# A change to a kernel

A Trainium2 kernel in raw Bass. Each change is traced through the code before it is run; then its result is given, and at the end why.

## The inputs

From the reference program:

~~~python
D_MODEL = 1024
BATCH = 1
SEQ = 512
DEPTH = 2
GRID_W = 64
CTX_LEN = 256
N_MIXERS = 2
N_RWKV = (DEPTH + N_MIXERS - 1) // N_MIXERS
N_MLA = DEPTH // N_MIXERS
NORM_EPS = 1e-6
RWKV_HEAD = 64
RWKV_HEADS = D_MODEL // RWKV_HEAD
DECAY_LORA = 64
ICLR_LORA = 64
GN_EPS = 64e-5
N_DIR = 2
MLA_HEADS = 16
QK_NOPE = 64
QK_ROPE = 32
V_HEAD = 64
Q_LORA = 384
KV_LORA = 256
MLA_GATE = MLA_HEADS * V_HEAD
MLA_IN = Q_LORA + KV_LORA + QK_ROPE + MLA_GATE
ROPE_THETA = 10000.0
Q_BLOCK = 128
HEAD_DIM = 64
BLK = 128
WINDOW = 128
EPS = 1e-6
NEG = -1e30
N_HEADS_A = 8
N_KV_A = 2
GROUP_A = N_HEADS_A // N_KV_A
N_HEADS_B = 8
N_KV_B = 2
GROUP_B = N_HEADS_B // N_KV_B
QA_W = N_HEADS_A * HEAD_DIM
KVA_W = N_KV_A * HEAD_DIM
QB_W = N_HEADS_B * HEAD_DIM
KVB_W = N_KV_B * HEAD_DIM
IN_AB = QA_W + 2 * KVA_W + QB_W + 2 * KVB_W
AB_SPLITS = (QA_W, QA_W + KVA_W, QA_W + 2 * KVA_W, QA_W + 2 * KVA_W + QB_W, QA_W + 2 * KVA_W + QB_W + KVB_W)
MIX_AB = QA_W + QB_W
N_HEADS_C = 8
N_GROUPS = 4
def setup_inputs(seed=0):
    out = dict(first_inputs(seed))
    for name, value in second_inputs(seed + 1).items():
        if name != "x":
            out[name + "_2"] = value
    return out
def setup_inputs(seed=0):
    import zlib
    import numpy as np
    out = dict(_drawn_inputs(seed))
    spreads = {}
    factors = {'norm_g': 2.991,
     'rwkv_w1': 6.669,
     'rwkv_w2': 5.363,
     'rwkv_a0': 5.872,
     'rwkv_k_a': 2.826,
     'rwkv_lnx_g': 4.849,
     'rwkv_lnx_b': 8.0,
     'mla_q_norm_g': 8.0,
     'mla_kv_norm_g': 8.0,
     'b_mod_2': 3.394,
     'norm_mix_2': 5.014,
     'qn_a_2': 8.0,
     'kn_a_2': 8.0,
     'sink_a_2': 8.0,
     'qn_b_2': 8.0,
     'kn_b_2': 8.0,
     'qn_c_2': 7.024,
     'kn_c_2': 7.927,
     'subln_c_2': 4.755,
     'b_group_2': 8.0,
     'b_expert_2': 5.936}
    for name, (base, spread) in spreads.items():
        noise = np.random.default_rng([zlib.crc32(name.encode()), seed]).standard_normal(out[name].shape)
        drawn = base * np.exp(spread * noise) if base else spread * noise
        out[name] = __import__('jax').numpy.asarray(drawn.astype(out[name].dtype))
    for name, factor in factors.items():
        out[name] = (out[name] * factor).astype(out[name].dtype)
    return out
~~~

## The kernel

This version passes the check below. Parts that the changes do not touch are left out, as marked.

~~~python
import math
import numpy as np
import concourse.bass as bass
from concourse import mybir
F32 = mybir.dt.float32
U32 = mybir.dt.uint32
ALU = mybir.AluOpType
ACT = mybir.ActivationFunctionType
AX = mybir.AxisListType
D = 1024
TX = 512
TC = 256
T = TX + TC
KT = 8
CH = 64
# ... lines 16 to 21 stand in the diff
        a = np.asarray(a, np.float32)
        full = np.zeros((128, a.shape[1]), np.float32)
        full[:a.shape[0]] = a
        cols[name] = (sum(p.shape[1] for p in parts), a.shape[1])
# ... lines 26 to 48 left out
    put("over", np.tile(96.0 * (31 - np.arange(32))[None, :], (128, 1)))
# ... lines 50 to 80 left out
    return cols, np.concatenate(parts, axis=1)
CC, CONSTS = const_table()
CTOT = CONSTS.shape[1]
class Sems:
    KEPT = ("w_landed",)
    def __init__(self, nc):
        self.nc, self.had = nc, {}
# ... lines 88 to 95 left out
class Steps:
    def __init__(self, sem, *rounds):
        self.sem = sem
        self.rounds = [{n: i for i, n in enumerate(r)} for r in rounds]
        self.base = [sum(len(r) for r in rounds[:i]) for i in range(len(rounds) + 1)]
# ... lines 101 to 103 left out
class Plan:
    def __init__(self, nc, arena, ps, I, out, scr, prm):
        self.nc, self.I, self.out, self.scr, self.prm = nc, I, out, scr, prm
        self.s = Sems(nc)
        self.arena, self.ps = arena, ps
        self.top = 0
        self.where = {}
        self.landed = {}
        self.X = self.take(KT, T)
        self.slots = [self.take(SLOT) for _ in range(2)]
        self.PRM = self.take(sum(n for _, n in prm.values()))
        self.base = ("ident", "ones", "bd", "eps", "fold")
        self.place(*self.base)
        self.MODS = [self.take(24, 2), self.take(24, 2), self.take(48, 2), self.take(48, 2)]
        self.cv = self.take(KT, 32)
        self.carried = arena[:, ARENA - T:ARENA]
    def take(self, *shape):
        n = int(np.prod(shape))
        ap = self.arena[:, self.top:self.top + n]
        self.top += n
        assert self.top <= ARENA, self.top
        if len(shape) == 1:
            return ap
        names = "abcd"[:len(shape)]
        return ap.rearrange(f"p ({' '.join(names)}) -> p {' '.join(names)}", **dict(zip(names, shape)))
# ... lines 129 to 139 left out
    def land(self, slot):
        name = f"w_landed{slot}"
        self.landed[name] = self.landed.get(name, 0) + 16
        return self.s[name], self.landed[name]
def kview(slot, kt, n):
    return slot[:, 0:kt * n].rearrange("p (k n) -> p k n", k=kt)
def kchunk(w, n0, n):
    return w.rearrange("(k p) n -> p k n", p=128)[:, :, n0:n0 + n]
# ... lines 148 to 168 left out
def root(K, act, sem, done, dst, src, scale):
    act.activation(dst, src, ACT.Ln, scale=scale, bias=K.C("eps")[:, 0:1]).then_inc(sem, 1)
    act.wait_ge(sem, done + 1)
    act.activation(dst, dst, ACT.Exp, scale=-0.5).then_inc(sem, 1)
class Sums:
    def __init__(self, K, name, SQ, rstd, n):
        self.K, self.SQ, self.rstd, self.n = K, SQ, rstd, n
        self.segs = SEGS if n == T else ((0, TX),)
        s = K.s
        self.sq, self.summed, self.rooted = s[f"{name}_sq"], s[f"{name}_summed"], s[f"{name}_rooted"]
        self.parts = KT
# ... lines 180 to 184 left out
    def pe_sum(self, pe, k):
        K, SQ = self.K, self.SQ[k % len(self.SQ)]
# ... lines 187 to 194 left out
class TokenSums(Sums):
    def __init__(self, K, name, SQ, rstd):
        super().__init__(K, name, SQ, rstd, T)
        self.parts = T // 128
# ... lines 199 to 203 left out
        K, (b, c) = self.K, divmod(t, 3)
        pe.wait_ge(self.sq, t + 1)
        mm(pe, K.ps[:, b, 128 * c:128 * c + 128], [(K.C("ones"), self.SQ[t % 2][:, k, :]) for k in range(KT)]).then_inc(self.summed, 1)
class Norm:
    def __init__(self, K, name, H, rstd, GS, g, MOD, sh, sc, sums=None, n=T):
        self.K, self.H, self.rstd, self.GS, self.sums = K, H, rstd, GS, sums
        self.g, self.MOD, self.sh, self.sc = g, MOD, sh, sc
        s = K.s
        self.gain, self.scaled, self.made = s[f"{name}_gain"], s[f"{name}_scaled"], s[f"{name}_made"]
        self.streams = ((0, 0, TX), (1, TX, TC)) if n == T else ((0, 0, TX),)
        self.ready = KT * len(self.streams)
# ... lines 215 to 218 left out
    def dve_gains(self, dve):
        GS, MOD = self.GS, self.MOD
# ... lines 221 to 248 left out
class OutProj:
    def __init__(self, K, name, w, O, MOD, gate, streams, free, first=2):
        self.K, self.w, self.O, self.MOD, self.gate, self.streams = K, w, O, MOD, gate, streams
        self.done, self.added = K.s[f"{name}_out_mm"], K.s[f"{name}_out_added"]
        self.free, self.first, self.banks = free, first, 8 - first
        self.wt = [K.land(i) for i in range(2)]
        self.total = 8 * len(streams)
# ... lines 256 to 259 left out
    def sp(self, sp):
        for c in range(2):
            sem, value = self.free[c]
            sp.wait_ge(sem, value)
            sp.dma_start(kview(self.K.slots[c], KT, 512), kchunk(self.w, c * 512, 512)).then_inc(self.wt[c][0], 16)
    def pe(self, pe, sums):
        K, i = self.K, 0
        for m in range(8):
# ... lines 268 to 271 left out
            for v, a, n in self.streams:
                if i >= self.banks:
                    pe.wait_ge(self.added, i - self.banks + 1)
                mm(pe, self.bank(i)[:, 0:n], [(w[:, k, j * 128:(j + 1) * 128], self.O[:, k, a:a + n]) for k in range(KT)]
                   ).then_inc(self.done, 1)
# ... lines 277 to 284 left out
    def dve(self, dve):
        K, i = self.K, 0
        for m in range(8):
            for v, a, n in self.streams:
                dve.wait_ge(self.done, i + 1)
# ... lines 290 to 292 left out
class Ahead:
    def __init__(self, K, srcs, free):
        self.K, self.srcs, self.free = K, srcs, free
        self.land = [K.land(i) for i in range(2)]
    def sp(self, sp):
        for i, (kt, n, src) in enumerate(self.srcs):
            sp.wait_ge(*self.free[i])
            sp.dma_start(kview(self.K.slots[i], kt, n), src).then_inc(self.land[i][0], 16)
REC_CONSTS = ("em0", "em1", "lm0", "lm1", "reset")
class RwkvIn:
    def __init__(self, K):
        self.K, self.s = K, K.s
        self.TW, self.TA = K.take(T), K.take(T)
        self.inner = K.top
        self.slots = [*K.slots, K.take(SLOT)]
# ... lines 308 to 320 left out
        self.land = [K.land(c % 3) for c in range(10)]
        self.used = [8 * (c + 1) for c in range(8)] + [66, 68]
    def over(self, e):
        s = self.s
        e.wait_ge(s["in_mm"], 68)
        e.wait_ge(s["in_evac"], 68)
        e.wait_ge(s["in_lerp"], 48)
    def sp(self, sp):
        K, s = self.K, self.s
# ... lines 330 to 335 left out
        for c in range(6):
            sp.dma_start(kview(self.modslots[c], KT, 512), kchunk(K.I["mod_w"][0], c * 512, 512)).then_inc(self.modland[c][0], 16)
        for c, (w, n0, n) in enumerate(self.chunks):
# ... lines 339 to 342 left out
            sp.dma_start(kview(self.slots[c % 3], KT, n), kchunk(w, n0, n)).then_inc(self.land[c][0], 16)
        for name in REC_CONSTS:
            sp.dma_start(K.where[name], K.const(name)).then_inc(s["rec_consts"], 16)
    def pe(self, pe):
        K, s = self.K, self.s
# ... lines 348 to 364 left out
        for c, (_, _, n) in enumerate(self.chunks):
            w = kview(self.slots[c % 3], KT, n)
            pe.wait_ge(*self.land[c])
# ... lines 368 to 377 left out
        K, s = self.K, self.s
# ... lines 379 to 405 left out
    def dve(self, dve):
        K, s = self.K, self.s
# ... lines 408 to 416 left out
        H, XX, LP = self.H, self.XX, self.LP
# ... lines 418 to 431 left out
    def pool(self, pool):
        K, s = self.K, self.s
        H, XX = self.H, self.XX
# ... lines 435 to 455 left out
class HeadPair:
    def __init__(self, K):
        self.R, self.K, self.V, self.kk = (K.take(T) for _ in range(4))
class OperandSet:
    def __init__(self, K):
        self.AR, self.EM, self.LM = (K.take(4, 2, 64) for _ in range(3))
        self.BKt = K.take(2, 4, 64)
        self.Vt = K.take(4, 64)
class Recurrence:
    BEHIND = 7
    FIRST, LAST = -34, 305
# ... lines 467 to 469 left out
    def __init__(self, K, into):
        self.K, self.s, self.into = K, K.s, into
        s = K.s
        self.TW, self.TA = into.TW, into.TA
        K.top = into.inner
# ... lines 475 to 487 left out
        self.SP, self.Us, self.Gs = ([K.take(64) for _ in range(2)] for _ in range(3))
# ... lines 489 to 565 left out
    def sp(self, sp):
        K, s = self.K, self.s
# ... lines 568 to 580 left out
        for r in range(24, 36):
            sp.dma_start(K.scr["yb"][r * 128:(r + 1) * 128].rearrange("p (c n) -> p c n", n=128),
                         K.const("zero")[:, 0:128].unsqueeze(1).broadcast_to([128, 8, 128])).then_inc(s["yb_zero"], 16)
# ... lines 584 to 611 left out
        K, s, i = self.K, self.s, 2 * w + d
        out, into = s[f"raw{d}_out"], s[f"raw{d}_in"]
# ... lines 614 to 625 left out
        K, s = self.K, self.s
# ... lines 627 to 644 left out
    def sp_mod(self, sp, c):
        w, _, n, _, _, _ = self.chunks[c]
        sp.dma_start(kview(self.K.slots[1], KT, 512), kchunk(w, n * 512, 512)).then_inc(self.modland[c][0], 16)
    def pe(self, pe):
        K, s = self.K, self.s
# ... lines 650 to 652 left out
        for t, d, u, b in self.beats():
# ... lines 654 to 670 left out
            if d == 1:
                self.pe_heads(pe, t)
                if due := self.mod_due(t):
# ... lines 674 to 678 left out
                    if step == 0:
                        pe.wait_ge(*self.modland[i])
                        mod_sums(pe, ps[:, 7, :], K.cv, kview(K.slots[1], KT, 512)).then_inc(s["mod_sums"], 1)
# ... lines 682 to 686 left out
        K, i = self.K, 2 * w + d
# ... lines 688 to 765 left out
        K, bd = self.K, self.K.C("bd")
# ... lines 767 to 792 left out
        K, s, ps = self.K, self.s, self.K.ps
# ... lines 794 to 855 left out
        K, s, ps = self.K, self.s, self.K.ps
# ... lines 857 to 893 left out
        K, s, ps = self.K, self.s, self.K.ps
# ... lines 895 to 925 left out
        K, c = self.K, (ci if d == 0 else 3 - ci)
# ... lines 927 to 952 left out
        K, inm, inv = self.K, self.inm[d], self.inv[d]
# ... lines 954 to 956 left out
    def dve_operands(self, dve, d, w, b):
        K, i, m = self.K, 2 * w + d, w // 3
# ... lines 959 to 965 left out
        if b == 0:
# ... lines 967 to 975 left out
            if d == 1:
                dve.tensor_tensor(c_, lw, c_, ALU.subtract).then_inc(up, 1)
                dve.wait_ge(up, opv.at(i, "rev"))
                dve.tensor_tensor(c4, c4, pc.unsqueeze(2).broadcast_to([128, 4, 64]), ALU.add).then_inc(up, 1)
# ... lines 980 to 1005 left out
        K, i = self.K, 2 * w + d
# ... lines 1007 to 1027 left out
    def dve_diag(self, dve, w, part):
# ... lines 1029 to 1037 left out
        for b in ((2, 4), (8,))[part]:
# ... lines 1039 to 1053 left out
            for k in range(n):
                out = corner[:, :, k, :] if b == 2 else corner[:, k, :, :]
                dve.tensor_reduce(out.unsqueeze(3), self.piece(W, b, k), AX.X, ALU.add).then_inc(dv.sem, 1)
# ... lines 1057 to 1061 left out
        K, s, ps = self.K, self.s, self.K.ps
# ... lines 1063 to 1103 left out
    def over(self, e):
        s = self.s
        e.wait_ge(self.tlv.sem, self.tlv.at(7, "out"))
        e.wait_ge(s["mod_added"], 30)
        e.wait_ge(s["yb_zero"], 192)
        e.wait_ge(s["o_stored0"], 64)
        e.wait_ge(s["o_stored1"], 64)
class RwkvOut:
    def __init__(self, K, into, rec):
        self.K, self.s, self.rec = K, K.s, rec
        K.top = into.inner
        self.O = K.take(KT, T)
        self.proj = OutProj(K, "rwkv", K.I["rwkv_w_out"], self.O, K.MODS[0], 16, ((0, 0, TX), (1, TX, TC)),
                            ((rec.opm.sem, 48), (K.s["mod_sums"], 30)))
    def sp(self, sp):
        self.proj.sp(sp)
        self.rec.over(sp)
        sp.dma_start(self.O, self.K.scr["rkvg"][4].rearrange("k p t -> p k t")).then_inc(self.s["o_landed"], 16)
# ... lines 1122 to 1129 left out
    def over(self, e):
        e.wait_ge(self.proj.added, self.proj.total)
class Heads:
    def __init__(self, K, name, jobs, width, scale, value_banks):
        self.K, self.jobs, self.scale, self.value_banks = K, jobs, scale, value_banks
        s = K.s
        self.P = [K.take(T) for _ in range(4)]
        self.PT = [K.take(6, 128) for _ in range(2)]
        self.small = [K.take(8) for _ in range(12)]
        self.width = width
        self.scored, self.turned, self.valued = s[f"{name}_scored"], s[f"{name}_turned"], s[f"{name}_valued"]
        self.max, self.expd, self.sums, self.out = s[f"{name}_max"], s[f"{name}_exp"], s[f"{name}_sums"], s[f"{name}_out"]
        self.pt0, self.pt1 = s[f"{name}_pt0"], s[f"{name}_pt1"]
        self.max_at, self.exp_at, self.sums_at = [0], [0], [0]
        for q, k, segs, masks, sink, v, kts, dst in jobs:
            copies = len(self.pieces(segs, masks)) if masks is not None else 0
            self.max_at.append(self.max_at[-1] + copies + (2 if sink is None else 3))
            self.exp_at.append(self.exp_at[-1] + (1 if sink is None else 2))
            self.sums_at.append(self.sums_at[-1] + (1 if sink is None else 2))
# ... lines 1149 to 1163 left out
        _, _, segs, masks, _, _, _, _ = self.jobs[n]
# ... lines 1165 to 1174 left out
        q, k, segs, _, _, _, _, _ = self.jobs[n]
# ... lines 1176 to 1181 left out
        K, P = self.K, self.P[n % 4]
# ... lines 1183 to 1188 left out
        _, _, _, _, _, v, kts, dst = self.jobs[n]
# ... lines 1190 to 1204 left out
        _, _, _, _, sink, _, _, _ = self.jobs[n]
        src, dst, _ = self.view(n)
# ... lines 1207 to 1214 left out
        _, _, segs, masks, sink, _, _, _ = self.jobs[n]
        src, _, _ = self.view(n)
# ... lines 1217 to 1282 left out
    def over(self, e):
        N = len(self.jobs)
        e.wait_ge(self.out, N)
        e.wait_ge(self.pt1, N)
        e.wait_ge(self.sums, self.sums_at[N])
class MlaIn:
    def __init__(self, K, before):
        self.K, self.s, self.before = K, K.s, before
        K.place("mC", "mS", "mP")
        self.GATE = K.take(KT, TX)
        self.QC, self.KC, self.KPE = K.take(3, TX), K.take(2, T), K.take(T)
        self.rstd, GS = K.take(T), K.take(KT, 2)
        self.inner = K.top
        self.slots = [*K.slots, K.take(SLOT), K.take(SLOT)]
        self.H = K.take(KT, T)
        self.sq, self.rk, self.kw = K.take(5, T), K.take(T), K.take(SLOT)
        self.sums = Sums(K, "mlan", [self.sq[:, k, :] for k in range(2)], self.rstd, T)
        self.norm = Norm(K, "mlan", self.H, self.rstd, GS, K.PR("norm_g1"), K.MODS[1], 0, 8, self.sums)
        self.chunks = [(0, 384), (384, 288), (672, 512), (1184, 512)]
        self.land = [K.land(i) for i in range(4)]
        self.land_qb = [K.land(i) for i in range(2)]
    def over(self, e):
        s = self.s
        e.wait_ge(s["mla_evac"], 17)
        e.wait_ge(s["mla_lat"], 8)
        e.wait_ge(s["mla_rope_pool"], 2)
        e.wait_ge(s["ctx2_landed"], 16)
    def sp(self, sp):
        K, s = self.K, self.s
        win = K.I["mla_w_in"]
        for c, (n0, n) in enumerate(self.chunks):
            if c < 2:
                sp.wait_ge(self.before.proj.done, 8 * (c + 1))
            else:
                self.before.over(sp)
            sp.dma_start(kview(self.slots[c], KT, n), kchunk(win, n0, n)).then_inc(self.land[c][0], 16)
# ... lines 1319 to 1323 left out
        for c in range(2):
            sp.wait_ge(s["mla_mm"], (3, 9)[c])
            sp.dma_start(kview(K.slots[c], 3, 768), kchunk(K.I["mla_w_qb"], 768 * c, 768)).then_inc(self.land_qb[c][0], 16)
# ... lines 1327 to 1337 left out
    def pe(self, pe):
        K, s, ps = self.K, self.s, self.K.ps
        groups = [(i, self.land[c] if i in (0, 3, 9, 13) else None, kview(self.slots[c], KT, self.chunks[c][1])[:, :, c0:c0 + cn], ps[0:cn, i % 5, 0:n], a, n)
                  for i, (c, c0, cn, a, n) in enumerate(self.groups())]
        for c in range(2):
            pe.wait_ge(*self.land[c])
        self.norm.pe_first(pe, [(out, w, a, n, s["mla_mm"]) for _, _, w, out, a, n in groups[0:5]])
        for i, land, w, out, a, n in groups[5:]:
            if land:
                pe.wait_ge(*land)
# ... lines 1348 to 1362 left out
        K, s, ps = self.K, self.s, self.K.ps
# ... lines 1364 to 1388 left out
        K, s, ps = self.K, self.s, self.K.ps
# ... lines 1390 to 1409 left out
        K, s = self.K, self.s
# ... lines 1411 to 1415 left out
class MlaHeads:
    def __init__(self, K, into):
        self.K, self.s, self.into = K, K.s, into
        K.top = into.inner
        self.VV, self.OT = K.take(6, D), K.take(4, D)
        self.Qs, self.Ks = [K.take(TX) for _ in range(2)], [K.take(T) for _ in range(2)]
        self.rt = K.take(TX)
        jobs = []
        for h in range(16):
            for qb in range(4):
                jobs.append((self.Qs[h % 2][0:96, qb * 128:(qb + 1) * 128], self.Ks[h % 2][0:96, :], SEGS, None, None,
                             self.VV[:, :, 64 * h:64 * h + 64], range(6), self.OT[:, qb, 64 * h:64 * h + 64]))
        self.heads = Heads(K, "mla", jobs, 64, 1.0 / math.sqrt(96), (6,))
        s = K.s
        self.mm, self.evac = s["mlah_mm"], s["mlah_evac"]
        self.O = None
# ... lines 1432 to 1439 left out
    def over(self, e):
        self.heads.over(e)
# ... lines 1442 to 1449 left out
        K, s, into, ps = self.K, self.s, self.into, self.K.ps
# ... lines 1451 to 1506 left out
        K, s, ps = self.K, self.s, self.K.ps
# ... lines 1508 to 1521 left out
        K, s = self.K, self.s
# ... lines 1523 to 1533 left out
class MlaOut:
    def __init__(self, K, into, heads):
        self.K, self.s, self.into, self.heads = K, K.s, into, heads
        self.O = K.take(KT, TX)
        self.proj = OutProj(K, "mla", K.I["mla_w_out"], self.O, K.MODS[1], 16, ((0, 0, TX),),
                            ((heads.mm, heads.mm_at(7, "q")), (heads.mm, heads.mm_at(15, "q"))), first=3)
# ... lines 1540 to 1542 left out
        K, s = self.K, self.s
# ... lines 1544 to 1552 left out
        K, s = self.K, self.s
# ... lines 1554 to 1560 left out
    def over(self, e):
        e.wait_ge(self.proj.added, self.proj.total)
class FinalNorm:
    def __init__(self, K, heads, before):
        self.K, self.s, self.heads, self.before = K, K.s, heads, before
        K.top = heads.into.inner
        self.CQ, self.SQ = K.take(KT, TC), [[K.take(TX) for _ in range(2)] for _ in range(2)]
        self.r, self.rr, self.ms = K.take(TX), K.take(TX), K.take(T)
    def pe_context(self, pe):
        K, s = self.K, self.s
# ... lines 1571 to 1573 left out
        K, s = self.K, self.s
# ... lines 1575 to 1578 left out
    def act(self, act):
        K, s = self.K, self.s
# ... lines 1581 to 1583 left out
        for k in range(KT):
            self.before.proj.wait_tile(act, k)
# ... lines 1586 to 1590 left out
        act.activation(self.r, K.ps[:, 0, :], ACT.Ln, scale=1.0 / D, bias=K.C("eps")[:, 0:1]).then_inc(rooted, 1)
# ... lines 1592 to 1597 left out
        K, s = self.K, self.s
# ... lines 1599 to 1605 left out
    def over(self, e):
        e.wait_ge(self.s["fin_vec"], 8)
        e.wait_ge(self.s["fin_rooted"], 5)
class Rope:
    def __init__(self, K, name, tiles, gains, units, tables):
        self.K, self.tiles, self.gains, self.units, self.tables = K, tiles, gains, units, tables
        self.tmp = [K.take(TX) for _ in range(2)]
        self.Z = [K.take(T) for _ in range(3)]
        self.R = [K.take(2, TX) for _ in range(2)]
        s = K.s
        self.sq, self.taken, self.summed, self.rooted = s[f"{name}_sq"], s[f"{name}_taken"], s[f"{name}_ssum"], s[f"{name}_sroot"]
        self.swapped = [s[f"{name}_swapped{i}"] for i in range(3)]
        self.cos, self.sin, self.added, self.scaled = s[f"{name}_cos"], s[f"{name}_sin"], s[f"{name}_added"], s[f"{name}_sscaled"]
        self.items = [(z, a, w) for z, tile in enumerate(tiles) for a, w in (SEGS if tile.shape[1] == T else ((0, TX),))]
# ... lines 1620 to 1643 left out
    def sp(self, sp, first=0, last=None):
# ... lines 1645 to 1652 left out
    def pool(self, pool):
        for z, tile in enumerate(self.tiles):
# ... lines 1655 to 1657 left out
            pool.tensor_tensor(tile, tile, self.tables[0][:, 0:tile.shape[1]], ALU.mult).then_inc(self.cos, 1)
    def dve_turn(self, dve, z):
        tile, Z = self.tiles[z], self.Z[z % 3][:, 0:self.tiles[z].shape[1]]
        dve.wait_ge(self.swapped[z % 3], 64 * (z // 3 + 1))
        dve.tensor_tensor(Z, Z, self.tables[1][:, 0:tile.shape[1]], ALU.mult).then_inc(self.sin, 1)
# ... lines 1663 to 1669 left out
        dve.tensor_tensor(rows, rows, self.R[u % 2][:, :, 0:w], ALU.mult).then_inc(self.scaled, 1)
    def over(self, e):
# ... lines 1672 to 1678 stand in the diff
        self.QK = [K.take(5, T) for _ in range(2)]
        self.VT = K.take(6, 2, 128)
        GS = K.take(KT, 2)
        self.inner = K.top
        tiles = [self.QK[h][:, m, :] for h in range(2) for m in range(5)]
        self.rope = Rope(K, "ab", tiles, [K.PR(("kn_" if m == 4 else "qn_") + "ab"[h])[:, 0:1] for h in range(2) for m in range(5)],
                         [t.rearrange("p (j n) -> p j n", j=2) for t in tiles], (K.C("aC"), K.C("aR")))
        self.slots = [*K.slots, K.take(SLOT), K.take(SLOT)]
        self.norm = Norm(K, "ab", K.take(KT, T), K.carried, GS, K.PR("norm_mix0"), K.MODS[2], 0, 8)
        self.land = [*ahead.land, K.land(2), K.land(3)]
    ITEMS, VALUES = 20, 12
    def sp(self, sp):
        K, s = self.K, self.s
        for c in range(2, 4):
            n = (512, 256)[c % 2]
            sp.dma_start(kview(self.slots[c], KT, n), kchunk(K.I["w_in_ab"], 768 * (c // 2) + 512 * (c % 2), n)).then_inc(self.land[c][0], 16)
# ... lines 1695 to 1697 left out
    def pe(self, pe):
        K, s, H, rope = self.K, self.s, self.norm.H, self.rope
# ... lines 1700 to 1703 left out
        pe.wait_ge(*self.land[0])
# ... lines 1705 to 1707 left out
        for i in range(4, self.ITEMS):
            _, a, n = rope.items[i]
            half, e = divmod(i, 10)
            if (half, e) in ((0, 8), (1, 0), (1, 8)):
                pe.wait_ge(*self.land[2 * half + e // 8])
# ... lines 1713 to 1728 left out
        K, s = self.K, self.s
# ... lines 1730 to 1760 left out
    def over(self, e):
        self.rope.over(e)
        e.wait_ge(self.s["ab_evac"], self.VALUES)
class AbHeads:
    SCALE = 64 ** -0.5
# ... lines 1766 to 1776 stand in the diff
        self.scored, self.turned, self.valued = s["abh_scored"], s["abh_turned"], s["abh_valued"]
        self.max, self.expd, self.normed, self.out = s["abh_max"], s["abh_exp"], s["abh_normed"], s["abh_out"]
        self.pt, self.sinks, self.sums = s["abh_pt"], s["abh_sinks"], s["abh_sums"]
        self.sink_at = [2 * sum(h == 0 for h, _, _ in self.rows[:n]) for n in range(self.N + 1)]
        self.sum_at = [sum(2 - h for h, _, _ in self.rows[:n]) for n in range(self.N + 1)]
# ... lines 1782 to 1785 left out
        half, _, qb = self.rows[n]
# ... lines 1787 to 1795 left out
        return sum(w for _, w in self.keys(n))
# ... lines 1797 to 1805 left out
        half, _, qb = self.rows[n]
        if half or qb >= 4:
            return []
        K, w = self.K, self.keys(n)[0][1]
# ... lines 1810 to 1827 left out
        K, into = self.K, self.into
# ... lines 1829 to 1858 left out
        half, m, _ = self.rows[n]
        pe.wait_ge(self.pt, 2 * n + 2)
        pe.wait_ge(self.expd, min(2 * n + 8, 2 * self.N))
        tiles, out = self.tiles(n), self.values_at(n)
# ... lines 1863 to 1879 left out
        K, ps = self.K, self.K.ps
# ... lines 1881 to 1902 left out
    def dve(self, dve):
        K = self.K
# ... lines 1905 to 1907 left out
        for what, n in self.rounds(((0, "max"), (4, "out"), (1, "norm"))):
# ... lines 1909 to 1932 left out
            else:
                dve.wait_ge(self.valued, n + 1)
                dve.tensor_copy(self.O[:, 4 * half + m, qb * 128:(qb + 1) * 128], self.values_at(n)).then_inc(self.out, 1)
    def over(self, e):
# ... lines 1937 to 1943 stand in the diff
    def pe(self, pe, sums):
        self.heads.over(pe)
        self.proj.pe(pe, sums)
    def act(self, act, sums):
        self.proj.act(act, sums)
    def dve(self, dve):
        self.proj.dve(dve)
    def over(self, e):
        e.wait_ge(self.proj.added, self.proj.total)
# ... lines 1953 to 1959 stand in the diff
        self.Qs, self.Ks, self.VV = K.take(8, TX), K.take(8, T), K.take(6, D)
        self.inner = K.top
        K.place(*self.consts)
        GS = K.take(KT, 2)
# ... lines 1964 to 1967 left out
        self.slots = [*K.slots, K.take(SLOT)]
        self.norm = Norm(K, "c", K.take(KT, T), K.carried, GS, K.PR("norm_mix1"), K.MODS[3], 0, 8)
        self.land = [*ahead.land, *(K.land(c % 3) for c in range(2, 6))]
    ITEMS, VALUES = 24, 12
    ENDS = (4, 8, 16, 24, 30, 36)
    def sp(self, sp):
        K, s = self.K, self.s
        for c in range(2, 6):
            if c >= 3:
                sp.wait_ge(s["c_mm"], self.ENDS[c - 3])
            sp.dma_start(kview(self.slots[c % 3], KT, 512), kchunk(K.I["w_in_c"], 512 * c, 512)).then_inc(self.land[c][0], 16)
# ... lines 1979 to 1987 left out
    def weights(self, pe, i, c):
        if i == (0, *self.ENDS)[c]:
            pe.wait_ge(*self.land[c])
        return kview(self.slots[c % 3], KT, 512)
    def pe(self, pe):
        K, s, H, rope = self.K, self.s, self.norm.H, self.rope
# ... lines 1994 to 2017 left out
        K, s = self.K, self.s
# ... lines 2019 to 2033 left out
        K, s, rope = self.K, self.s, self.rope
# ... lines 2035 to 2055 left out
    def over(self, e):
        self.rope.over(e)
        e.wait_ge(self.s["c_evac"], self.VALUES)
class CHeads:
    SCALE = 64 ** -0.5
    JOBS = 32
# ... lines 2062 to 2072 stand in the diff
        self.pt, self.squared = s["ch_pt"], s["ch_squared"]
    def scores_at(self, n, c):
        b = 2 * ((2 * n + c) % 3)
# ... lines 2076 to 2078 left out
    def rows(self, n):
        h, qb = divmod(n, 4)
        return self.OT[:, qb, 128 * h:128 * h + 128]
# ... lines 2082 to 2087 left out
        K, ps = self.K, self.K.ps
# ... lines 2089 to 2156 left out
                dve.tensor_scalar(self.rows(n), self.values_at(n), sm[:, 4:5], None, ALU.mult).then_inc(self.out, 1)
    def over(self, e):
        e.wait_ge(self.squared, self.JOBS)
# ... lines 2160 to 2165 stand in the diff
    def sp(self, sp):
        self.proj.sp(sp)
    def pe(self, pe, sums):
        K, s = self.K, self.s
        self.heads.over(pe)
        for i in range(8):
            qb, c = divmod(i, 2)
            pe.wait_ge(s["c_sub"], 3 + qb)
            turn4(pe, K.ps[:, i, :], [self.heads.OT[:, qb, m * 128:(m + 1) * 128] for m in range(4 * c, 4 * c + 4)], K.C("ident")
# ... lines 2175 to 2177 left out
        self.proj.pe(pe, sums)
    def act(self, act, sums):
        K, s, SS = self.K, self.s, self.heads.SS
# ... lines 2181 to 2187 left out
    def dve(self, dve):
        K, s, SS, sub = self.K, self.s, self.heads.SS, self.s["c_sub"]
# ... lines 2190 to 2194 left out
        for qb in range(4):
            rows = self.heads.OT[:, qb, :].rearrange("p (h n) -> p h n", h=8)
            dve.tensor_tensor(rows, rows, SS[:, qb, :].unsqueeze(2).broadcast_to([128, 8, 128]), ALU.mult).then_inc(sub, 1)
# ... lines 2198 to 2202 left out
    def over(self, e):
        e.wait_ge(self.proj.added, self.proj.total)
ROWS = 96
RING = 8
# ... lines 2207 to 2221 left out
class Blocks:
    def __init__(self, K, moe, tag, xs):
        self.K, self.moe, self.xs, self.n = K, moe, xs, len(xs)
        s = K.s
        self.ab, self.y, self.p = s[f"{tag}_ab"], s[f"{tag}_y"], s[f"{tag}_p"]
        self.silu, self.bt, self.sum, self.prod, self.at = (s[f"{tag}_{w}"] for w in ("silu", "bt", "sum", "prod", "at"))
        self.y0, self.y1 = s[f"{tag}_y0"], s[f"{tag}_y1"]
        self.turned, self.ht0, self.ht1 = s[f"{tag}_turned"], s[f"{tag}_ht0"], s[f"{tag}_ht1"]
        self.gathered = [s[f"{tag}_gathered{i}"] for i in range(3)]
        self.stored = [s[f"{tag}_stored{i}"] for i in range(2)]
        self.order = [(i - w // 2, w) for i in range(self.n + 1) for w in range(3) if 0 <= i - w // 2 < self.n]
        self.place = {bw: q for q, bw in enumerate(self.order)}
    def over(self, e):
        e.wait_ge(self.y, self.n)
        e.wait_ge(self.y0, 3 * self.n)
        e.wait_ge(self.y1, self.n)
        for i in range(2):
            e.wait_ge(self.stored[i], 16 * ((self.n + 1 - i) // 2))
    def weight(self, i, w):
        slot = self.moe.slots[self.place[i, w] % RING]
        return kview(slot, 8, 512) if w < 2 else kview(slot, 4, 1024)
# ... lines 2243 to 2246 left out
        K = self.K
# ... lines 2248 to 2257 left out
    def pe(self, pe):
        K, ps = self.K, self.K.ps
        self.pe_turn(pe, 0)
        for i in range(self.n + 1):
            if i < self.n:
# ... lines 2263 to 2270 left out
                strips(pe, ps[:, b, :], ps[:, b + 1, :], HT, self.weight(i, 0), self.weight(i, 1), 8).then_inc(self.ab, 1)
            if i + 1 < self.n:
                self.pe_turn(pe, i + 1)
            if i:
                AT, w2 = self.moe.AT[(i - 1) % 2], self.weight(i - 1, 2)
# ... lines 2276 to 2280 left out
                strips(pe, ps[:, 6, :], ps[:, 7, :], AT, w2[:, :, 0:512], w2[:, :, 512:1024], 4).then_inc(self.y, 1)
# ... lines 2282 to 2294 left out
        K, ps = self.K, self.K.ps
# ... lines 2296 to 2327 left out
        ps, moe = self.K.ps, self.moe
# ... lines 2329 to 2348 left out
    def pool(self, pool):
        moe = self.moe
        for i in range(self.n):
            if i >= 3:
                pool.wait_ge(self.turned, 2 * (i - 3) + 2)
            x = self.xs[i]
            pool.indirect_dma_start(out=moe.HG[i % 3][0:ROWS, :], out_offset=None, in_=self.K.scr["htok"][0:moe.nt, :],
                                    in_offset=bass.IndirectOffsetOnAxis(ap=moe.IDX[0:ROWS, x:x + 1], axis=0)).then_inc(self.gathered[i % 3], 16)
# ... lines 2357 to 2363 stand in the diff
        I, l = self.K.I, self.moe.layer
        for q, (i, w) in enumerate(self.order):
            if q < RING:
# ... lines 2367 to 2374 stand in the diff
        self.sems = [K.s[f"{tag}_w{i}"] for i in range(RING)]
    def landed(self, i, w):
        q = self.place[i, w]
        return self.sems[q % RING], 16 * (q // RING + 1)
    def sp(self, sp):
        I, l, experts = self.K.I, self.moe.layer, {}
        for q, (i, w) in enumerate(self.order):
            if w == 0:
                experts[i] = sp.value_load(self.moe.EXI[0:1, i:i + 1].bitcast(mybir.dt.int32), min_val=0, max_val=31)
# ... lines 2384 to 2390 stand in the diff
        self.sem, self.n = sem, 0
    def __call__(self, ins):
# ... lines 2393 to 2401 stand in the diff
        self.NB = 32 + self.NX
        self.tag = f"moe{layer}"
        self.consts = ("tri", "eidx", "over", "jidx", "tokid", "edge", "place", "more")
# ... lines 2405 to 2410 left out
        self.DST, self.WTS, self.blk = K.take(2, tiles), K.take(2, tiles), K.take(2, tiles)
        self.DIX = K.take(2, tiles).bitcast(U32)
        self.IDX = K.take(48).bitcast(U32)
# ... lines 2414 to 2421 stand in the diff
        assert K.top <= early + 3 * D + 2 * KT * ROWS
        K.top = early
        self.HG = [K.take(D) for _ in range(3)]
# ... lines 2425 to 2427 left out
        self.YS = [K.take(D) for _ in range(2)]
        inner = K.top
        H = K.take(KT, T)
        self.HTOK = [K.take(D), K.take(D), *self.YS]
        K.top = inner
        self.slots += [K.take(SLOT), K.take(SLOT)]
        K.top = inner
        self.SQ = [K.take(KT, 128) for _ in range(2)]
        K.top = inner
# ... lines 2437 to 2446 left out
        self.experts, self.gate = s[f"{t}_experts"], s[f"{t}_gate"]
# ... lines 2448 to 2451 left out
        self.all_used = self.mixturned, 1
    def stored(self, e):
# ... lines 2454 to 2463 stand in the diff
    def over(self, e):
        e.wait_ge(self.added, 8 * self.tiles)
    def when_more(self, e, body):
        self.blocks.over(e)
        e.wait_ge(self.experts, 2)
        with e.If(e.value_load(self.EXN[0:1, 0:1].bitcast(mybir.dt.int32), min_val=0, max_val=self.NX) > 0):
            body(e)
# ... lines 2471 to 2477 stand in the diff
        self.blocks.sp(sp)
        self.when_more(sp, self.more.sp)
# ... lines 2480 to 2542 left out
    def act(self, act, after=None):
# ... lines 2544 to 2556 left out
        act.wait_ge(self.experts, 3)
# ... lines 2558 to 2566 left out
    def dve(self, dve):
# ... lines 2568 to 2576 left out
        dve.tensor_tensor(self.L, ps[:, 4, 0:36 * self.tiles].rearrange("p (t n) -> p t n", n=36),
                          K.PR(f"rb{self.layer}").unsqueeze(1).broadcast_to([128, self.tiles, 36]), ALU.add).then_inc(self.logged, 1)
# ... lines 2579 to 2677 left out
    def dve_more(self, dve):
        K, did, ove = self.K, self.chain, self.ove
        did(dve.tensor_tensor(self.cmp, bcast(ove, 16), K.C("jidx").unsqueeze(2).broadcast_to([128, 16, 32]), ALU.is_le))
        dve.tensor_copy(self.EXN.bitcast(U32), ove[:, 31:32]).then_inc(self.experts, 1)
# ... lines 2682 to 2687 left out
        dve.tensor_copy(self.EXI.bitcast(U32), self.EXF).then_inc(self.experts, 1)
    def dve_weights(self, dve):
# ... lines 2690 to 2707 left out
        dve.tensor_tensor(self.WTS[:, 1, :].unsqueeze(2), wb, t, ALU.mult).then_inc(self.experts, 1)
    def pool(self, pool):
# ... lines 2710 to 2718 left out
        for i in range(2 * tiles):
            tt, j = divmod(i, 2)
            pool.indirect_dma_start(out=self.GA[i], out_offset=None, in_=K.scr["yb"][0:self.NB * ROWS, :],
                                    in_offset=bass.IndirectOffsetOnAxis(ap=self.DIX[:, j, tt:tt + 1], axis=0)).then_inc(self.got[i], 16)
def program(nc, I, out, scr, prm):
    with nc.sbuf_tensor("arena", [128, ARENA], F32) as arena, nc.psum_tensor("ps", [128, 8, 512], F32) as ps:
        K = Plan(nc, arena, ps, I, out, scr, prm)
        mark = K.top
# ... lines 2727 to 2783 left out
            heads.pool(pool)
def second_part(K, mark):
# ... lines 2786 to 2792 stand in the diff
        @block.sync
        def _(sp):
            ab.sp(sp)
            aout.sp(sp)
# ... lines 2797 to 2799 left out
        def _(pe):
            ab.pe(pe)
            heads.pe(pe)
            aout.pe(pe, moe.sums)
# ... lines 2804 to 2811 left out
        def _(dve):
            ab.dve(dve)
            heads.dve(dve)
            aout.dve(dve)
# ... lines 2816 to 2819 left out
            ab.pool(pool)
            moe.pool(pool)
def third_part(K, mark):
# ... lines 2823 to 2829 stand in the diff
            c.sp(sp)
            cout.sp(sp)
            moe.sp(sp)
# ... lines 2833 to 2873 left out
def _layout(I):
# ... lines 2875 to 2910 left out
    out = {
# ... lines 2912 to 2928 left out
        "w_in_ab": np.ascontiguousarray(_paired(I["w_in_ab_2"][0].T).T),
        "w_out_ab": _paired(np.asarray(I["w_out_ab_2"][0]), 512),
        "w_in_c": I["w_in_c_2"][0],
        "w_out_c": I["w_out_c_2"][0],
    }
# ... lines 2934 to 2940 stand in the diff
    out = nc.dram_tensor("out_0", (D, TX), F32, kind="ExternalOutput").ap()
    scr = {
# ... lines 2943 to 2945 left out
        "htok": nc.dram_tensor("htok", (T, D), F32, kind="Internal").ap(),
        "yb": nc.dram_tensor("yb", (48 * 96, D), F32, kind="Internal").ap(),
# ... lines 2948 to 2959 left out
~~~

## The check

Each version is built for the chip and then run in the instruction-level simulator with its race detector on. The run must end, and the outputs must be finite and agree with the reference within bounds. A version can fail by a data race, a semaphore race, a deadlock, NaN or inf, wrong values, a read of memory that it has not written, or a refusal by the build. The simulator fills memory that was never written with NaN and refuses most reads of bytes that still belong to an earlier tile.

## Change 1, to the kernel above

~~~diff
--- before.py
+++ after.py
@@ -16,6 +16,7 @@
 SEGS = ((0, 384), (384, 384))
 ARENA = 53200
 SLOT = 4096
+FIRST = 20224
 def const_table():
     cols, parts = {}, []
     def put(name, a):
@@ -1672,7 +1673,7 @@
         e.wait_ge(self.scaled, len(self.units))
 class AbIn:
     def __init__(self, K, mark, ahead):
-        self.K, self.s = K, K.s
+        self.K, self.s, self.mark = K, K.s, mark
         K.top = mark
         self.consts = ("aC", "aR", "wprev", "wnext")
         K.place(*self.consts)
@@ -1766,11 +1767,12 @@
     def __init__(self, K, into):
         self.K, self.s, self.into = K, K.s, into
         K.top = into.inner
-        self.O = K.take(KT, T)
         self.P = [[K.take(T) for _ in range(2)] for _ in range(4)]
         self.PT = [[K.take(6, 128) for _ in range(2)] for _ in range(2)]
         self.small = [K.take(4, 2) for _ in range(6)]
         self.nsink = K.take(8)
+        K.top = max(K.top, into.mark + FIRST)
+        self.O = K.take(KT, T)
         self.rows = [(half, m, qb) for half in range(2) for m in range(4) for qb in range(6)]
         self.N = len(self.rows)
         s = K.s
@@ -1937,7 +1939,7 @@
         e.wait_ge(self.out, self.N)
 class AbOut:
     def __init__(self, K, into, heads):
-        self.K, self.heads = K, heads
+        self.K, self.heads, self.reads = K, heads, into.mark + FIRST
         self.proj = OutProj(K, "ab", K.I["w_out_ab"], heads.O, K.MODS[2], 16, ((0, 0, TX), (1, TX, TC)), ((K.s["ab_mm"], 32), (K.s["ab_mm"], 32)))
     def sp(self, sp):
         self.proj.sp(sp)
@@ -1953,7 +1955,7 @@
 LAM0 = 0.8 - 0.6 * math.exp(-0.3)
 class CIn:
     def __init__(self, K, mark, ahead):
-        self.K, self.s = K, K.s
+        self.K, self.s, self.mark = K, K.s, mark
         K.top = mark
         self.consts = ("aC", "aR")
         self.lam = K.take(8)
@@ -2062,11 +2064,12 @@
     def __init__(self, K, into):
         self.K, self.s, self.into = K, K.s, into
         K.top = into.inner
-        self.OT = K.take(4, D)
         self.P = [[K.take(T) for _ in range(2)] for _ in range(4)]
         self.PT = [K.take(6, 128) for _ in range(2)]
         self.small = [K.take(8) for _ in range(8)]
         self.SS, self.junk = K.take(4, 8), K.take(128)
+        K.top = max(K.top, into.mark + FIRST)
+        self.OT = K.take(4, D)
         s = K.s
         self.scored, self.turned, self.valued = s["ch_scored"], s["ch_turned"], s["ch_valued"]
         self.max, self.expd, self.mixed, self.out = s["ch_max"], s["ch_exp"], s["ch_mixed"], s["ch_out"]
@@ -2160,6 +2163,7 @@
 class COut:
     def __init__(self, K, into, heads):
         self.K, self.s, self.into, self.heads = K, K.s, into, heads
+        self.reads = into.mark + FIRST
         self.O = K.take(KT, TX)
         free = (K.s["c_mm"], 36)
         self.proj = OutProj(K, "c", K.I["w_out_c"], self.O, K.MODS[3], 16, ((0, 0, TX),), (free, free))
@@ -2357,7 +2361,7 @@
 class ExpertBlocks(Blocks):
     def __init__(self, K, moe, tag):
         super().__init__(K, moe, tag, range(32))
-        self.lands = [K.land(q % RING) for q in range(len(self.order))]
+        self.lands = [K.land((q - 4) % RING) for q in range(len(self.order))]
     def landed(self, i, w):
         return self.lands[self.place[i, w]]
     def sp(self, sp):
@@ -2367,8 +2371,8 @@
                 self.moe.slot_free(sp, q)
             else:
                 sp.wait_ge(*self.user(q))
-            name, n = (("w1", 512), ("w3", 512), ("w2", 1024))[w]
-            sp.dma_start(self.weight(i, w), kchunk(I[f"{name}_{l}"][i], 0, n)).then_inc(self.lands[q][0], 16)
+            name = ("w1", "w3", "w2")[w]
+            sp.dma_start(self.moe.slots[q % RING], I[f"{name}_{l}"][i]).then_inc(self.lands[q][0], 16)
 class MoreBlocks(Blocks):
     def __init__(self, K, moe, tag):
         super().__init__(K, moe, tag, range(32, moe.NB))
@@ -2384,7 +2388,7 @@
             if q >= RING:
                 sp.wait_ge(*self.user(q))
             name = ("w1", "w3", "w2")[w]
-            sp.dma_start(self.weight(i, w), I[f"{name}_{l}"][bass.ds(experts[i], 1), :, :].rearrange("o (k p) n -> p (o k) n", p=128)
+            sp.dma_start(self.moe.slots[q % RING].unsqueeze(1), I[f"{name}_{l}"][bass.ds(experts[i], 1), :, :].rearrange("o p n -> p o n")
                          ).then_inc(self.landed(i, w)[0], 16)
 class Chain:
     def __init__(self, sem):
@@ -2393,9 +2397,9 @@
         ins.then_inc(self.sem, 1)
         self.n += 1
 class Moe:
-    def __init__(self, K, mark, layer, before, slot_free):
-        self.K, self.s, self.layer, self.before, self.early = K, K.s, layer, before, slot_free
-        K.top = mark
+    def __init__(self, K, mark, layer, heads, before, slot_free):
+        self.K, self.s, self.layer, self.heads, self.before, self.early = K, K.s, layer, heads, before, slot_free
+        K.top = mark + 8
         self.nt = nt = T if layer == 0 else TX
         self.tiles = tiles = nt // 128
         self.NX = 2 * nt // ROWS
@@ -2414,8 +2418,9 @@
         self.EXF, self.EXI, self.EXN = K.take(16), K.take(16), K.take(1)
         self.cmp, self.wr = K.take(16, 32), K.take(KT, 36)
         rstd, GS = K.take(T), K.take(KT, 2)
-        self.slots = [*K.slots, *(K.take(SLOT) for _ in range(4))]
-        self.GA = [self.slots[2 + i // 4][:, 1024 * (i % 4):1024 * (i % 4) + 1024] for i in range(2 * tiles)]
+        self.slots = [*(K.take(SLOT) for _ in range(4)), *K.slots]
+        assert before.reads >= K.top
+        self.GA = [self.slots[i // 4][:, 1024 * (i % 4):1024 * (i % 4) + 1024] for i in range(2 * tiles)]
         early = K.top
         self.LT = K.take(T)
         self.A1, self.A, self.S = K.take(2 * tiles, self.NB + 1), K.take(2 * tiles, self.NB), K.take(2 * tiles, ROWS)
@@ -2454,10 +2459,10 @@
         for j in range(4):
             e.wait_ge(self.hstored[j], 16 * ((self.tiles + 3 - j) // 4))
     def slot_free(self, e, i):
-        if i < 2:
-            e.wait_ge(*self.early[i])
+        if i < 4:
+            self.heads.over(e)
         elif i < 6:
-            self.before.over(e)
+            e.wait_ge(*self.early[i - 4])
         else:
             e.wait_ge(self.hevac, 2 * self.tiles)
             self.stored(e)
@@ -2471,7 +2476,7 @@
             self.more.over(e)
     def sp(self, sp):
         K, s = self.K, self.s
-        self.before.over(sp)
+        self.heads.over(sp)
         sp.dma_start(self.wr, K.I[f"router{self.layer}"].rearrange("(k p) n -> p k n", p=128)).then_inc(self.tables, 16)
         for name in self.consts:
             sp.dma_start(K.where[name], K.const(name)).then_inc(self.tables, 16)
@@ -2786,7 +2791,7 @@
     ab = AbIn(K, mark, K.ahead)
     heads = AbHeads(K, ab)
     aout = AbOut(K, ab, heads)
-    moe = Moe(K, mark, 0, aout, ((aout.proj.done, 8), (aout.proj.done, 16)))
+    moe = Moe(K, mark, 0, heads, aout, ((aout.proj.done, 8), (aout.proj.done, 16)))
     after = TokenSums(K, "end", moe.SQ, K.carried)
     K.ahead = Ahead(K, [(KT, 512, kchunk(K.I["w_in_c"], c * 512, 512)) for c in range(2)], (moe.all_used, moe.all_used))
     with K.nc.Block() as block:
@@ -2823,7 +2828,7 @@
     c = CIn(K, mark, K.ahead)
     heads = CHeads(K, c)
     cout = COut(K, c, heads)
-    moe = Moe(K, mark, 1, cout, ((cout.proj.done, 4), (cout.proj.done, 8)))
+    moe = Moe(K, mark, 1, heads, cout, ((cout.proj.done, 4), (cout.proj.done, 8)))
     with K.nc.Block() as block:
         @block.sync
         def _(sp):
@@ -2934,7 +2939,8 @@
     for l in range(2):
         out[f"router{l}"] = np.ascontiguousarray(np.concatenate([I["w_group_2"][l], I["w_expert_2"][l]], axis=1))
         for n in ("w1", "w3", "w2"):
-            out[f"{n}_{l}"] = I[f"{n}_2"][l]
+            w = np.asarray(I[f"{n}_2"][l])
+            out[f"{n}_{l}"] = np.ascontiguousarray(w.reshape(32, -1, 128, w.shape[2]).transpose(0, 2, 1, 3)).reshape(32, 128, SLOT)
     return cols, out
 def build(nc, arrays, prm):
     I = {n: nc.dram_tensor(f"in_{n}", a.shape, F32, kind="ExternalInput").ap() for n, a in arrays.items()}
~~~

### Trace

1. Hunks in order.
 - `FIRST = 20224` is a new arena offset in fp32 columns.
 - `AbIn` and `CIn` store `self.mark`.
 - `AbHeads.O` moves behind P, PT, small and nsink, to at least `mark + FIRST`. `CHeads.OT` moves likewise, behind SS and junk.
 - `AbOut` and `COut` gain `reads = into.mark + FIRST`.
 - `ExpertBlocks.lands` uses `(q - 4) % RING`.
 - Both expert DMAs load a whole slot from a repacked `[32, 128, SLOT]` input.
 - `Moe` takes `heads`, starts at `mark + 8`, puts its four own slots at 0..3 and `K.slots` at 4, 5, moves GA to slots 0..2, and asserts `before.reads >= K.top`.
 - `slot_free` and `Moe.sp` wait on `heads.over` instead of `before.over`.
 - Two call sites change, and `_layout` repacks w1, w3, w2.

2. Layout in the C part. `lam` takes 8; Qs is 8·512 = 4096, Ks 8·768 = 6144, VV 6·1024 = 6144, so inner = mark+16392. P takes 8·768 = 6144 to 22536, PT 4·768 = 3072 to 25608, small 64 to 25672, SS 32 to 25704, junk to 25832. `max(K.top, into.mark + FIRST)` keeps 25832; OT runs 25832..29928 and `COut.O` 29928..34024, the same end as before. The suspicion is that SS, read by `cout.act` and `cout.dve` after the heads, falls under an early weight load. Early loads end at or below mark+20224 by the new assert, and SS starts at 25672. `lam` at mark..mark+8 is kept by `K.top = mark + 8`.

3. Layout in the AB part. QK is 7680, VT 1536 and GS 16 behind four tables whose widths are left out; the heads add 6144+3072+48+8. O starts at mark+20224 or later through the `max`. The early loads stop at `before.reads`, so O cannot be hit while PE reads it.

4. Is everything below mark+20224 dead at `heads.over`? AB waits for `out` = N = 48. The last `out` copy follows `dve.wait_ge(self.valued, n + 1)`, and the values matmul follows `pe.wait_ge(self.pt, 2 * n + 2)` and an `expd` wait. So P, PT, VT and the Q/K tiles have been consumed through a semaphore chain. DVE's max and norm rounds precede that out. The norm H and `AbIn.slots` were used up before the heads. C waits `squared` = 32, a step after each job's output, so the same chain covers Qs, Ks, VV and P. The body that counts `squared` is left out, but OT is above the loads anyway.

5. Did the tables act as a proxy for `before.over`? Formerly `tables` on SP came only after `before.over`; now it may come earlier. An engine that waits only on `tables` and then writes at `early` or above would touch O. DVE runs `aout.dve` first, whose last trip has `dve.wait_ge(self.done, i + 1)` with i+1 = 16, so PE has read O fully before any DVE routing write to A1, A or S. LT and HTOK depend on H, H depends on rstd, and rstd depends on sums over all eight tiles of X, each added after its projection. The waits at 2544-2556 and 2568-2576 are left out, but the data dependence already puts these writes after the reads of O.

6. The squares of `moe.sums` are written during `aout`, while O is still read. Their placement is in 2437-2446, left out, but follows `K.top = inner`. inner lies behind HG (3072), lines left out, and YS (2048). The bound in `assert K.top <= early + 3 * D + 2 * KT * ROWS` suggests another 1536 there, which puts inner at least 6656 above `early`. O is 6144 long, starting near FIRST. With `early` close to FIRST the squares lie above O; the exact gap cannot be formed. In C they may overlap OT, but `turn4` reads of OT precede `self.proj.pe(pe, sums)` on PE, whose matmuls complete in program order, and a square of a tile follows its addition. This AB gap stays as a residual risk.

7. Slots against semaphores. `land((q - 4) % 8)`: q=0 → 4, q=3 → 7, q=4 → 0, q=5 → 1, q=6 → 2, q=7 → 3, q=8 → 4, q=95 → 3. Slots 4, 5 are K.slots[0], [1], matching names `w_landed0` and `w_landed1` used by OutProj and Ahead. Running totals follow construction order: aout's lands, then moe's, then `K.ahead`'s, and the loads run in that order. On `w_landed0` the q=4 load waits `aout.proj.done` ≥ 8, after PE's wait for the out weights, so no wait can be met by the wrong increment. The C part uses done 4 and 8 for one stream, which also fits.

8. `slot_free`: q 0..3 call `heads.over`; q 4, 5 use `self.early[i - 4]`, indices 0 and 1; q 6, 7 keep hevac and stored. The slots taken at `inner`, appended by `self.slots += [...]`, remain indices 6 and 7 and alias H. That index grouping matches.

9. Can SP block? Its order is `ab.sp`, `aout.sp`, `moe.sp`. The out-projection weights are issued before `heads.over(sp)`, and the heads need nothing behind it in that stream. Later waits on done, hevac and stored were there before in the same order. No cycle forms.

10. GA: 12 entries over slots 0..2 in layer 0, 8 over slots 0..1 in layer 1. Ahead writes K.slots, now 4 and 5, after `mixturned` 1; GA and those are disjoint, as needed because the gathered rows may still be read. The gather reads `yb` rows of all blocks, so all weight slots are finished; the waits in 2710-2718 are left out.

11. Repacked weights. w1: `[32,1024,512]` → `(32, 8, 128, 512)` → transpose `(32, 128, 8, 512)` → 4096 per partition. w2: `[32,512,1024]` → `(32, 4, 128, 1024)` → `(32, 128, 4, 1024)` → 4096. `kview(slot, 8, 512)` and `kview(slot, 4, 1024)` read exactly "(k n)" with row k·128+p. Destination `slots[q % RING]` equals `weight(i, w)`'s slot, since place[order[q]] = q. Both sides are `[128, 4096]`.

12. MoreBlocks: the destination `.unsqueeze(1)` is [128,1,4096]; the source `ds` gives [1,128,4096], rearranged to [128,1,4096]. Partitions stay in dim 0, as the Trainium skill's SBUF page requires. Each partition is a 16 KiB run, far under the DMA page's 65,535 descriptors per engine.

13. Build checks: Moe grows by 8 columns, and its totals cannot be formed from the printed lines. The known parts below `early` add to 8 + 16384 + 768 + 16 + 512 + 288 + 33 + 48 + 48 = 18105; constants and the left-out takes must fit 2119. tri and the logits fit plausibly, and FIRST looks sized for this sum. Names `heads`, `reads`, `mark` are all set before `Moe` reads them.

14. Weighing: no printed line gives a fault. The riskiest new access is the early weight load into slots 0..3 while the out projection reads O; `assert before.reads >= K.top` with the `max(...)` placement closes it. What remains is the unseen place of the squares in the AB part and the unseen space sums. The forecast is a pass.

Verdict before the run: it passes the check (chance of passing: 80 in 100).

### Result

The version passed the check. It also gave the right result on a Trainium2 chip.

## Why change 1 passed

A near version failed with a semaphore race:

~~~text
SemaphoreRace: SP (I-21487) increments semaphore 106:w_landed0 from 192 to 208 and is not ordered after PE (I-23785)'s wait for it >= 192, which can be met by SP (I-21473) (incremented it to 192) and also by this update: on hardware the wait may pass after either.
~~~

From that version to this one:

~~~diff
--- before.py
+++ after.py
@@ -2362,5 +2362,5 @@
     def __init__(self, K, moe, tag):
         super().__init__(K, moe, tag, range(32))
-        self.lands = [K.land(q % RING) for q in range(len(self.order))]
+        self.lands = [K.land((q - 4) % RING) for q in range(len(self.order))]
     def landed(self, i, w):
         return self.lands[self.place[i, w]]
@@ -2400,5 +2400,5 @@
     def __init__(self, K, mark, layer, heads, before, slot_free):
         self.K, self.s, self.layer, self.heads, self.before, self.early = K, K.s, layer, heads, before, slot_free
-        K.top = mark
+        K.top = mark + 8
         self.nt = nt = T if layer == 0 else TX
         self.tiles = tiles = nt // 128
~~~

The likeliest break was the early expert loads. `slot_free` now lets q 0..3 go after `self.heads.over(e)`, while PE may not yet have reached its waits for the out-projection weights. `self.slots = [*(K.take(SLOT) for _ in range(4)), *K.slots]` puts `K.slots` at 4 and 5, and `K.land((q - 4) % RING)` turns the semaphores with them: q=0 counts on `w_landed4`, and `w_landed0` first rises at q=4, behind `self.early[i - 4]`. That is `aout.proj.done` at 8, a count PE reaches after its own weight wait (that wait's line is not printed).

The near version had `K.land(q % RING)`. Its q=0 load, gated only by the heads, counted on `w_landed0`, likely SP I-21487 (192 to 208); I-21473 is then the out-weight load that reached 192, and PE I-23785 the waiter. The addends of the 192 are partly unprinted.

The rule behind the message: an increment that could also meet a pending wait, and that the wait did not count, must be ordered after that wait or after the increments that the wait counted. The DMA page's caution about two in-flight DMAs sharing one semaphore points the same way.

The other difference, `mark + 8`, keeps `lam` out of Moe's space; the message does not concern it, and its effect alone is not run.

The trace in hindsight. Step 7 decided it: it followed the rotated semaphores and closed `w_landed0` with `aout.proj.done` ≥ 8, the order the near version lacked.

Step 2 is false: "PT 4·768 = 3072 to 25608". `CHeads.PT` is two tiles, 1536, ending at 24072; so small ends at 24136, not 25672, SS starts at 24136, junk ends at 24296, OT is 24296..28392 and `COut.O` ends at 32488. All stay above 20224, so its conclusion stands.

Step 6 guessed at left-out takes for the squares' place, step 13 at the unseen space, and steps 5 and 7 leaned on unprinted waits. The pass settles the space and assert doubts, and shows no race reported on the squares.

To carry over. When a change reorders buffer slots and releases some loads earlier, check that each slot's landing semaphore turns with it, and that its next increment is ordered, for every earlier wait on that semaphore, after the wait or after the increments that the wait counted.
